# A change to a kernel

A Trainium2 kernel in raw Bass. Each change is traced through the code before it is run; then its result is given, and at the end why.

## The inputs

From the reference program:

~~~python
D_MODEL = 1024
BATCH = 1
SEQ = 256
DEPTH = 2
HEAD_DIM = 64
MOBA_HEADS = 8
MOBA_BLOCK = 256
MOBA_TOPK = 3
SB_HEADS = 8
MLA_HEADS = 8
MLA_Q_LORA = 256
MLA_KV_LORA = 128
MLA_NOPE = 64
MLA_ROPE = 32
MLA_V = 64
MLA_QK = MLA_NOPE + MLA_ROPE
ROPE_THETA = 500000.0
PARTIAL_ROT = HEAD_DIM // 4
Q_BLOCK = 128
D_FF = 2816
N_BRANCH = 3
BRANCH_W = 512
N_SUB = 3
EPS = 1e-6
MOBA_W = MOBA_HEADS * HEAD_DIM
SB_W = SB_HEADS * HEAD_DIM
SPLIT_1 = 3 * MOBA_W
SPLIT_2 = SPLIT_1 + 3 * SB_W
SPLIT_3 = SPLIT_2 + MLA_Q_LORA
SPLIT_4 = SPLIT_3 + MLA_KV_LORA
SPLIT_5 = SPLIT_4 + MLA_ROPE
N_IN = SPLIT_5 + N_BRANCH * D_MODEL
ROPE_THETA_2 = 10000.0
NORM_EPS = 1e-6
BIG = 1e9
NSA_HEADS = 8
NSA_KV_GROUPS = 2
NSA_HEADS_PER_GROUP = NSA_HEADS // NSA_KV_GROUPS
CMP_BLOCK = 32
CMP_STRIDE = 16
CMP_HIDDEN = 256
SLC_BLOCK = 64
SLC_TOPK = 16
WINDOW = 512
NSA_WIDTH = NSA_HEADS * HEAD_DIM
NSA_KV_WIDTH = NSA_KV_GROUPS * HEAD_DIM
DIFF_HEADS = 4
DIFF_QK_WIDTH = DIFF_HEADS * 2 * HEAD_DIM
def setup_inputs(seed=0):
    out = dict(first_inputs(seed))
    for name, value in second_inputs(seed + 1).items():
        if name != "x":
            out[name + "_2"] = value
    return out
def setup_inputs(seed=0):
    import zlib
    import numpy as np
    out = dict(_drawn_inputs(seed))
    spreads = {}
    factors = {'mla_q_norm': 4.281,
     'cmp_pos_k_2': 25.289,
     'cmp_k_w2_2': 2.675,
     'cmp_pos_v_2': 5.178,
     'diff_lq1_2': 4.712,
     'diff_lk1_2': 8.0,
     'diff_lq2_2': 3.483,
     'diff_lk2_2': 8.0,
     'diff_subln_2': 4.208,
     'sgu_norm_2': 8.0,
     'b_merge_2': 8.0,
     'sgu_b_2': 3.443,
     'ffn_norm_2': 2.92}
    for name, (base, spread) in spreads.items():
        noise = np.random.default_rng([zlib.crc32(name.encode()), seed]).standard_normal(out[name].shape)
        drawn = base * np.exp(spread * noise) if base else spread * noise
        out[name] = __import__('jax').numpy.asarray(drawn.astype(out[name].dtype))
    for name, factor in factors.items():
        out[name] = (out[name] * factor).astype(out[name].dtype)
    return out
~~~

## The kernel

This version passes the check below. Parts that the changes do not touch are left out, as marked.

~~~python
import math
from collections import Counter
from contextlib import ExitStack, contextmanager
import numpy as np
import concourse.bass as bass
from concourse import mybir
F32 = mybir.dt.float32
F32R = mybir.dt.float32r
I32 = mybir.dt.int32
ALU = mybir.AluOpType
ACT = mybir.ActivationFunctionType
AX = mybir.AxisListType
P = 128
S = 256
D = 1024
KD = D // P
DEPTH = 2
FF = 2816
HD = 64
HEADS = 8
NJ = FF // 256
TW = 2048
RING = 3
EPS = 1e-6
NEG = -1e30
MLA_NOPE, MLA_ROPE = 64, 32
MLA_QK = MLA_NOPE + MLA_ROPE
C_CMP, N_CMP = 32, (S - 32) // 16 + 1
G = 2
FFN_TILES = 3 * NJ
MIX1_TILES = 39
MIX2_TILES = 42
B1_TILES = 2 * FFN_TILES + MIX1_TILES
B2_TILES = MIX2_TILES + FFN_TILES
N_TILES = DEPTH * (B1_TILES + B2_TILES)
# ... lines 36 to 39 left out
for _name, _w in [("ident", 128), ("inv1024", 128), ("negmask", 256), ("cmask", 30), ("cmask01", 30),
                  ("invf", 1), ("rsign", 1), ("eps", 1), ("lam_init", 4)]:
    CONSTS[_name] = (_at, _at + _w)
    _at += _w
N_CONST = _at
# ... lines 45 to 58 stand in the diff
N_BLOCK2 = _at
PAR1 = {}
_at = 0
for _name, _w in [("ada_b", 72), ("norm_pre", 24), ("norm_post", 24), ("b_gate", 24), ("q_norm", 2), ("kv_norm", 1)]:
    PAR1[_name] = (_at, _at + _w)
# ... lines 64 to 76 stand in the diff
    "bsq_ready": 12,
# ... lines 78 to 87 left out
LAYER2 = {
    "a_ready": 11, "aux_out": 5, "aux_ready": 5, "cl_ready": 1, "cp_ready": 1, "cs_ready": 1, "ct_out": 1,
    "ct_ready": 2, "cx_ready": 1, "e_ready": 24, "fills": 32, "g_chunks": 11, "gates": 12, "gh_pre": 1,
    "gh_ready": 1, "gl_ready": 1, "gu_free": 11, "gb_ready": 11, "ga_ready": 11, "ub_ready": 11, "ua_ready": 11, "h_ready": 16, "hi_ready": 75, "hx_ready": 2,
# ... lines 92 to 98 stand in the diff
    "xsq_ready": 2,
# ... lines 100 to 105 left out
            "raw_full2": 2, "sil_ready": 2, "tile_used": 6}
ADA_BESIDE_1 = {"ada_used": 6, "ada_full0": 3, "ada_full1": 3}
ADA_BESIDE_2 = {"ada_used": 4, "ada_full0": 2, "ada_full1": 2}
class Tally:
    def __init__(self, eng, sems):
        self.eng, self.sems, self.n, self.loops = eng, sems, Counter(), []
    def value(self, name, n):
        v = n * UNIT.get(name, 1)
        for turn, per in self.loops:
            if per.get(name):
                v = turn * (per[name] * UNIT.get(name, 1)) + v
        return v
    def counts(self, name):
        self.n[name] += 1
        return self.sems[name], UNIT.get(name, 1)
    def next(self, name, k=1):
        self.n[name] += k
        return self.sems[name], self.value(name, self.n[name])
    def nth(self, name, n):
        assert n >= 1, (name, n)
        return self.sems[name], self.value(name, n)
    @contextmanager
    def loop(self, count, per):
        before = Counter(self.n)
        with self.eng.Fori(0, count) as turn:
            self.loops.append((turn, per))
            yield turn
            self.loops.pop()
        for name in set(self.n) | set(per):
            made = self.n[name] - before[name]
            assert made in (0, per.get(name, 0)), (name, made)
            if made or not self.loops:
                self.n[name] = before[name] + per.get(name, 0) * count
def build(nc, w, ada, xin, cin, posin, const_in, block1_in, par1_in, block2_in, norms2_in, final_in, out):
    ctx = ExitStack()
    with ctx:
        def sb(name, shape, dt=F32):
            return ctx.enter_context(nc.sbuf_tensor(name, [P] + list(shape), dt))
        raw = sb("raw", [RING, TW])
# ... lines 145 to 156 left out
        merged = sb("merged", [KD, S])
        set_a = sb("set_a", [20, S])
        set_b = sb("set_b", [12, S])
# ... lines 160 to 162 left out
        rstd = sb("rstd", [2, S])
        tables = sb("tables", [4, S])
        tables2 = sb("tables2", [2, S])
        const = sb("const", [N_CONST])
# ... lines 167 to 190 left out
        ps = ctx.enter_context(nc.psum_tensor("ps", [P, 8, 512], F32))
# ... lines 192 to 194 left out
        def c1(name):
            a, b = BLOCK1[name]
            return blk[:, a:b]
        def c2(name):
            a, b = BLOCK2[name]
            return blk[:, a:b]
# ... lines 201 to 209 left out
        H_BANK = (6, 7, 0, 1)
# ... lines 211 to 215 left out
        names = ["raw_full0", "raw_full1", "raw_full2", "hi_ready", "lo_ready", "tile_used",
                 "ada_full0", "ada_full1", "ada_used", "c_ready", "block1_over", "gt_ready", "first_used",
# ... lines 218 to 224 stand in the diff
                 "kr_ready", "m_free", "mh_ready", "ml_ready",
                 "aux_ready", "aux_out", "xb_ready", "cl_ready", "cs_ready", "cx_ready", "cp_ready",
                 "ct_ready", "ct_out", "rstd_ready", "vsum_ready", "ug_ready", "vr_ready", "oh_ready", "ol_ready",
# ... lines 228 to 230 left out
        sems = {n: ctx.enter_context(nc.semaphore(n)) for n in names}
# ... lines 232 to 253 left out
        def k_sb(h, lo, hi):
            return set_b[64 * (h % 2):64 * (h % 2) + 64, 4 + h // 2, lo:hi]
        def q_mla(h, lo, hi):
# ... lines 257 to 262 stand in the diff
        gs = ff[:, :, :]
        a32 = ff[:, 2:4, :]
        last_gates = set_b[:, 0:4, :]
# ... lines 266 to 324 left out
        def _(sp):
            sp.dma_start(cact[:, :], cin.partition_broadcast(P)).then_inc(s_c, 16)
            for i in (0, 3):
                sp.dma_start(first_ada[i], ada[i]).then_inc(s_first[i], 16)
            sp.dma_start(raw[:, 0, :], w[0]).then_inc(sems["raw_full0"], 16)
            for i in (6, 9, 12):
                sp.dma_start(first_ada[i], ada[i]).then_inc(s_first[i], 16)
            for i in (13, 14, 15):
                sp.wait_ge(sems["first_used"], i - 10)
                sp.dma_start(first_ada[i], ada[i]).then_inc(s_first[i], 16)
# ... lines 335 to 345 stand in the diff
                sp.dma_start(out[:, t, at], res[:, t, at]).then_inc(s_out, 16)
            sp.wait_ge(s_out, 64)
        @block.tensor
        def _(pe):
            T = Tally(pe, sems)
            mm = nc.tensor.matmul
            free6 = [None]
            fresh_h = [False]
            def blocks(out_ap, pairs, start=True, stop=True, skip=False):
                last = None
                for i, (sh, sl, mh, ml) in enumerate(pairs):
                    first, end = i == 0, i == len(pairs) - 1
# ... lines 358 to 361 left out
            def tile():
                slot = T.n["lo_ready"] % RING
                pe.wait_ge(*T.next("lo_ready"))
                return slot
            def wait_bank6():
                if free6[0]:
                    pe.wait_ge(*T.nth(*free6[0]))
# ... lines 369 to 374 left out
            def features(bank, slot, width=256, nk=KD, chunks=2):
# ... lines 376 to 399 left out
            def project(kind):
                slot = tile()
                bank = open_fill()
                last = features(bank, slot) if kind == "features" else tokens(bank, slot)
                last.then_inc(*T.counts("tile_used"))
# ... lines 405 to 407 left out
            def turn_rows():
                for t in range(2):
                    for c_ in range(2):
                        pe.wait_ge(*T.next("u1_ready" if (t, c_) == (1, 0) else "u_ready"))
                        for m in range(4 * c_, 4 * c_ + 4):
                            at = (m % 2) * S + t * P
# ... lines 414 to 417 left out
            def gate_row(i):
# ... lines 419 to 421 left out
                                               modf[:, i, 16 + m:17 + m].broadcast_to([P, P]), ident)
# ... lines 423 to 435 stand in the diff
                free6[0] = ("aux_out", T.n["aux_ready"])
            def scores(ins, units):
                k = T.n["s_ready"]
# ... lines 439 to 441 left out
                for lo, hi, at in ((0, 128, slice(0, 128)), (128, 256, slice(128, 384))):
                    for i, u in enumerate(units):
                        last = mm(ps[:, (k + i) % 2, at], ins.q(u, lo, hi), ins.k(u, 0, hi), start=True, stop=True)
                        if lo:
                            last.then_inc(*T.counts("s_ready"))
            def turn(ins, u):
# ... lines 448 to 453 left out
                src = bufB[:, 0 if ins.fused else u % 2, :]
# ... lines 455 to 470 left out
            def weigh(ins, u, ready, before=lambda u: None):
                if u % ins.pair_units == 0:
                    open_pair()
                pe.wait_ge(*T.next(ready, 2))
                units = (u, u + 1)
                o = [ps[a:b, 3, 0:S] for a, b in (ins.rows(i) for i in units)]
                first = ins.pair_units == 2 or u % 4 == 0
                for i in range(2):
                    emit = before(units[i])
                    if emit:
                        emit(o[i])
                        first = False
# ... lines 483 to 555 left out
            def output_projection(gate=None):
# ... lines 557 to 567 left out
                pe.wait_ge(*T.nth("pj_out", T.n["fills"]))
# ... lines 569 to 630 left out
            with T.loop(DEPTH, LAYER1):
# ... lines 632 to 634 left out
                free6[0] = None
# ... lines 636 to 650 stand in the diff
                    elif s < 6:
                        project("tokens")
                    elif s == 6:
                        project("features")
                    elif s == 7:
                        slot = tile()
# ... lines 657 to 664 stand in the diff
                        bank = open_fill()
# ... lines 666 to 672 left out
                        mm(stat[:, 0, :], c1("inv256"), sq[:, 1, :], start=False, stop=True)
                        mm(stat[:, 1, :], c1("inv128"), sq[:, 2, :], start=True, stop=True)\
                            .then_inc(*T.counts("stat_ready"))
# ... lines 676 to 683 stand in the diff
                        for i in range(4):
                            bank = open_fill()
                            for j in range(2):
                                col = (2 * i + j) * MLA_QK
                                last = blocks(ps[0:96, bank, j * S:(j + 1) * S],
                                              [(whi[:, slot, k * 768 + col:k * 768 + col + MLA_QK],
                                                wlo[:, slot, k * 768 + col:k * 768 + col + MLA_QK],
# ... lines 691 to 698 stand in the diff
                            bank = open_fill()
                            for j in range(2):
                                col = (2 * i + j) * P
                                last = blocks(ps[:, bank, j * S:(j + 1) * S],
# ... lines 703 to 710 stand in the diff
                                  for w_ in (whi, wlo)]
                            last = blocks(ps[:, bank, :],
# ... lines 713 to 727 stand in the diff
                        if s % 3 == 2:
# ... lines 729 to 742 left out
            with T.loop(DEPTH, LAYER2) as layer:
# ... lines 744 to 762 stand in the diff
                def gates_by_token():
                    for t in range(2):
                        last = mm(ps[:, 6, t * 32:t * 32 + 24], gT[0:24, t * P:(t + 1) * P],
# ... lines 766 to 780 left out
                def hidden_by_feature(kind):
                    pe.wait_ge(*T.nth("pj_out", T.n["fills"] - 1))
# ... lines 783 to 816 left out
                for h in range(HEADS):
# ... lines 818 to 820 left out
                                                   cmpl[:, i * N_CMP:(i + 1) * N_CMP], ident)
# ... lines 822 to 832 stand in the diff
                        project("features")
                    elif s in (9, 11, 13, 15):
                        merge_gate()
                def compressed(u):
# ... lines 837 to 839 left out
                    return lambda o: mm(o, vcm[0:N_CMP, h // 4, :], pcT[:, 2 * h:2 * h + 2, :]
                                        .rearrange("p a t -> p (a t)"), start=True, stop=False,
                                        skip_group_check=True)
# ... lines 843 to 857 stand in the diff
                wait_bank6()
# ... lines 859 to 872 left out
                last.then_inc(*T.counts("sg_ready"))
# ... lines 874 to 886 left out
        def _(act):
            T = Tally(act, sems)
            A = nc.scalar.activation
            def split_high():
                k = T.n["hi_ready"]
                slot = k % RING
                act.wait_ge(*T.next(f"raw_full{slot}"))
                if k - (RING - 1) >= 1:
                    act.wait_ge(*T.nth("tile_used", k - (RING - 1)))
                A(whi[:, slot, :], raw[:, slot, :], ACT.Copy).then_inc(*T.counts("hi_ready"))
# ... lines 897 to 905 left out
            def taken(rows=P):
                bank = 4 + T.n["pj_out"] % 2
                return ps[0:rows, bank, :]
# ... lines 909 to 911 left out
            def squares(src, n, ready, dst=None):
                for j in range(n // 2):
                    if ready:
                        act.wait_ge(*T.next(ready))
# ... lines 916 to 921 left out
            def root(n=1, bank=6):
# ... lines 923 to 925 left out
                A(rstd[:, 0:n, :], rstd[:, 0:n, :], ACT.Exp, scale=-0.5).then_inc(*T.counts("rstd_ready"))
# ... lines 927 to 933 left out
            def row_root(sums, t, col, dst, ready, after=None):
# ... lines 935 to 939 left out
                A(dst[:, t:t + 1], part[:, col:col + 1], ACT.Exp, scale=-0.5).then_inc(*ready)
# ... lines 941 to 973 left out
            def sublayer_begin(gain, shift=None, new_gain=True):
                if new_gain:
                    act.wait_ge(*T.next("mods_ready"))
                for m in range(KD):
                    if m % 2 == 0:
                        act.wait_ge(*T.next("tr_ready"))
                    src = ps[:, H_BANK[m // 2], m % 2 * S:(m % 2 + 1) * S]
# ... lines 981 to 998 left out
            def turned(ins, u, o0):
# ... lines 1000 to 1148 left out
                    act.wait_ge(sems["raw_full1"], 16)
# ... lines 1150 to 1213 left out
            with T.loop(DEPTH, LAYER2) as layer:
# ... lines 1215 to 1282 left out
                def beside_diff(s):
# ... lines 1284 to 1286 left out
                    elif s in (3, 4, 6, 8):
                        half = s // 6
# ... lines 1289 to 1333 left out
        def _(v):
            T = Tally(v, sems)
            tt, ts, stt = nc.vector.tensor_tensor, nc.vector.tensor_scalar, nc.vector.scalar_tensor_tensor
            def over(ap, n, axis=1):
                shape = list(ap.shape)
                shape.insert(axis, n)
                return ap.unsqueeze(axis).broadcast_to(shape)
# ... lines 1341 to 1349 left out
                if T.n["lo_ready"] < T.n["tile_used"] + RING:
# ... lines 1351 to 1355 left out
            def ada_unit(out_ap):
                slot = T.n["ada_used"] % 2
                v.wait_ge(*T.next(f"ada_full{slot}"))
                nc.vector.tensor_tensor_reduce(adat[:, slot, :], adat[:, slot, :], cact[:, :], 1.0, 0.0,
                                               ALU.mult, ALU.add, out_ap).then_inc(*T.counts("ada_used"))
# ... lines 1361 to 1377 left out
            def root():
                v.wait_ge(*T.next("rstd_ready"))
# ... lines 1380 to 1384 left out
            def add_result(t, ready):
                v.drain()
                v.wait_ge(*T.next(ready))
# ... lines 1388 to 1434 left out
            def new_gain():
# ... lines 1436 to 1449 stand in the diff
                if u >= 2:
# ... lines 1451 to 1495 left out
            def sticks(n, beside):
                w0 = T.n["w_ready"]
                for s in range(HEADS + 3):
# ... lines 1499 to 1510 left out
                    if 1 <= s <= HEADS:
                        u = s - 1
                        v.wait_ge(*T.next("l_ready"))
                        stt(out=bufB[:, u % 2, :], in0=bufA[:, u % 2, :], scalar=0.0, in1=bufB[:, u % 2, :],
                            op0=ALU.max, op1=ALU.add).then_inc(*T.counts("sp_ready"))
# ... lines 1516 to 1571 left out
            def ffn(ada_units=0, ada_if=None, after=lambda: None, more=None, plain=False):
# ... lines 1573 to 1577 left out
                def ada(step, turn=None, count=ada_units):
                    def units():
# ... lines 1580 to 1582 left out
                        at = 16 + 3 * step if ada_units == 3 else 2 * (step - 2)
                        if turn is not None:
                            at = turn * (2 * ada_units) + at
# ... lines 1586 to 1595 left out
                def gate_up():
# ... lines 1597 to 1599 left out
                    tt(gate_sum, gate_sum, ps[:, 4:6, 0:S], ALU.add).then_inc(*T.counts("ga_ready"))
# ... lines 1601 to 1603 left out
                    tt(up_sum, up_sum, ps[:, 6:8, 0:S], ALU.add).then_inc(*T.counts("ua_ready"))
                    v.drain()
                    v.wait_ge(*T.next("sil_ready"))
                    tt(a32, gate_sum, up_sum, ALU.mult).then_inc(*T.counts("gu_free"))
# ... lines 1608 to 1674 left out
            cos1, sin1 = tables[:, 0, :], tables[:, 1, :]
            cosm, sinm = tables[64:96, 2, :], tables[64:96, 3, :]
            with T.loop(DEPTH, LAYER1) as layer:
# ... lines 1678 to 1682 left out
                ffn(ada_units=3, after=lambda: (gate_of(0, 0.5), new_gate(), shift_scale(1), new_gain()))
# ... lines 1684 to 1696 stand in the diff
                    if s < 8:
                        tile_done(False)
                        T.n["pj_out"] += 1
                        last_modulation(s)
# ... lines 1701 to 1707 stand in the diff
                        T.n["pj_out"] += 1
# ... lines 1709 to 1721 left out
                        if T.n["lo_ready"] < T.n["tile_used"] + RING:
# ... lines 1723 to 1726 left out
                            rope_q(0)
# ... lines 1728 to 1734 stand in the diff
                        T.n["pj_out"] += 6
# ... lines 1736 to 1755 left out
            cos2, sin2 = tables2[:, 0, :], tables2[:, 1, :]
            with T.loop(DEPTH, LAYER2) as layer:
                nc.vector.tensor_copy(norms2[:, :], norms2_all[:, bass.ds(layer * 16, 16)])
                nc.vector.tensor_copy(lam[:, 6:8], c("lam_init")[:, bass.ds(layer * 2, 2)])
                v.drain()
                new_gain()
# ... lines 1762 to 1767 stand in the diff
                                                          lv[:, 128 * i + 64:128 * i + 128], 1.0, 0.0,
                                                          ALU.mult, ALU.add, lam[:, i:i + 1])
# ... lines 1770 to 1780 stand in the diff
                        for half in range(2):
                            src = x2[:, kind, g, 16 * half:16 * half + 240].rearrange("p (n c) -> p c n", c=16)
                            dst = xb32[kind].rearrange("p (c g n) -> p c g n", g=G, n=N_CMP)[:, 8 * half:8 * half + 8, g, :]
# ... lines 1784 to 1788 left out
                tt(lam[:, 5:6], c2("subln"), lam[:, 7:8], ALU.mult)
# ... lines 1790 to 1801 stand in the diff
                l15 = cmpl.rearrange("p (a n) -> p a n", n=N_CMP)
# ... lines 1803 to 1808 left out
                tt(l15, l15, over(cml[:, 0, :], N_CMP, 2), ALU.subtract).then_inc(*T.counts("cs_ready"))
# ... lines 1810 to 1820 left out
                tt(l15, l15, over(cml[:, 2, :], N_CMP, 2), ALU.mult)
                v.drain()
# ... lines 1823 to 1832 stand in the diff
                def branch_gate(u):
# ... lines 1834 to 1844 left out
                tt(rsum[:, 0, :], esum[:, :, 0], esum[:, :, 1], ALU.add).then_inc(*T.counts("vsum_ready"))
# ... lines 1846 to 1861 left out
                v.wait_ge(*T.next("sg_ready"))
# ... lines 1863 to 1869 left out
                tt(set_b[:, 0:4, :], set_b[:, 0:4, :], u_act, ALU.mult).then_inc(*T.counts("gh_pre"))
# ... lines 1871 to 1891 left out
            for t in range(2):
                for c_ in range(2):
                    tt(res[:, t, side(c_)], unit_x[:, t, side(c_)], final_row[:, side(c_)], ALU.mult).then_inc(s_final, 1)
        @block.gpsimd
        def _(g):
# ... lines 1897 to 1899 left out
            g.dma_start(norms2_all[:, :], norms2_in[:, 0:16 * DEPTH]).then_inc(s_load, 16)
            g.wait_ge(sems["first_used"], 16)
            for i in range(2):
                g.dma_start(adat[:, i, :], ada[16 + i]).then_inc(sems[f"ada_full{i}"], 16)
# ... lines 1904 to 1906 left out
            with g.Fori(0, (ADA_UNITS - 16) // 2 - 1) as turn:
                for i in range(2):
                    g.wait_ge(sems["ada_used"], turn * 2 + i + 1)
                    g.dma_start(adat[:, i, :], ada[bass.ds(turn * 2 + (18 + i), 1), :, :]
                                .rearrange("a p n -> p (a n)")).then_inc(sems[f"ada_full{i}"], 16)
            g.wait_ge(sems["block1_over"], 1)
            for l in range(DEPTH):
                if l:
                    g.wait_ge(sems["mix_done"], l)
# ... lines 1916 to 1918 left out
                g.affine_select(out=wt, in_=wt, compare_op=ALU.is_ge, fill=0.0, base=0, pattern=[[0, 4], [1, P]],
                                channel_multiplier=-1).then_inc(sems["wt_ready"], 1)
            g.wait_ge(sems["mix_done"], DEPTH)
# ... lines 1922 to 1924 left out
def constants():
# ... lines 1926 to 1928 left out
    def put(into, table, name, value):
        a, b = table[name]
        into[:, a:b] = value
# ... lines 1932 to 1941 left out
    half = HD // 2
    inv = (f(10000.0) ** (-np.arange(half, dtype=f) / f(half))).astype(f)
    put(c, CONSTS, "invf", inv[i % half][:, None])
    put(c, CONSTS, "rsign", np.where(i % HD < half, -1.0, 1.0)[:, None])
# ... lines 1946 to 1958 stand in the diff
        ang = (np.arange(S, dtype=f)[:, None] * fr[None, :]).astype(f)
        cos, sin = np.cos(ang).astype(f).T, np.sin(ang).astype(f).T
        ct, st = np.ones((P, S), f), np.zeros((P, S), f)
        for p in range(P):
            q = p % size - start
            if 0 <= q < n_rot:
# ... lines 1965 to 1972 stand in the diff
    put(b1, BLOCK1, "inv128", 1.0 / 128)
    sbm = np.zeros((P, 384), f)
# ... lines 1975 to 1977 left out
    put(b1, BLOCK1, "negmask_sb", sbm)
# ... lines 1979 to 1985 stand in the diff
    k = wm.shape[0] // P
    return wm[:, c0:c0 + n].reshape(k, P, n).transpose(1, 0, 2).reshape(P, k * n)
def weight_tiles(inp):
    tiles = np.zeros((N_TILES, P, TW), np.float32)
    n = [0]
    def put(a):
        tiles[n[0], :, :a.shape[1]] = a
        n[0] += 1
# ... lines 1994 to 2007 left out
        for half in halves:
# ... lines 2009 to 2051 left out
        for half in range(2):
# ... lines 2053 to 2075 left out
def kernel(**inputs):
# ... lines 2077 to 2083 stand in the diff
        "norm_post": columns(inp["norm_post"][l]), "b_gate": columns(inp["mix_b_gate"][l]),
        "q_norm": columns(inp["mla_q_norm"][l]), "kv_norm": columns(inp["mla_kv_norm"][l])}) for l in range(DEPTH)], axis=1)
    block2 = []
# ... lines 2087 to 2093 stand in the diff
            "sgu_wT": inp["sgu_w_2"][l].transpose(2, 0, 1).reshape(P, 512),
            "w2k": np.concatenate([w2k, w2k], axis=2).reshape(P, 256),
# ... lines 2096 to 2113 left out
~~~

## The check

Each version is built for the chip and then run in the instruction-level simulator with its race detector on. The run must end, and the outputs must be finite and agree with the reference within bounds. A version can fail by a data race, a semaphore race, a deadlock, NaN or inf, wrong values, a read of memory that it has not written, or a refusal by the build. The simulator fills memory that was never written with NaN and refuses most reads of bytes that still belong to an earlier tile. The race detector takes semaphore waits and drains, with what follows from them, as order. Queue order serves between TensorE's matmuls and transposes, except in the row-tile case below; on another engine it does not order a compute instruction's write after an earlier compute instruction's read, whatever the distance. It also counts as data races, when nothing orders them, two engines on one PSUM bank and 32-partition quadrant, reads included; two matmuls from different row tiles of one tiling mode into one bank and quadrant; and two Pool instructions in which different Q7 cores both read or both write the same 16 partitions, the cores being counted from each operand's start partition. A wait on an engine's compute instruction covers its earlier compute instructions. Most reads of SBUF or PSUM bytes last written under another tensor's name are refused, padding included.

## Change 1, to the kernel above

~~~diff
--- before.py
+++ after.py
@@ -45,14 +45,14 @@
 N_MATRICES = CONSTS["invf"][0]
 BLOCK1 = {}
 _at = 0
-for _name, _w in [("perm_moba", 128), ("perm_mla", 128), ("neg_lower", 128), ("neg_ones", 128),
+for _name, _w in [("neg_lower", 128), ("neg_ones", 128),
                   ("inv256", 128), ("inv128", 128), ("negmask_sb", 384)]:
     BLOCK1[_name] = (_at, _at + _w)
     _at += _w
 N_BLOCK1 = _at
 BLOCK2 = {}
 _at = 0
-for _name, _w in [("perm_half", 128), ("inv128", 128), ("b_merge", 24), ("subln", 1), ("sgu_norm", 4),
+for _name, _w in [("inv128", 128), ("b_merge", 24), ("subln", 1), ("sgu_norm", 4),
                   ("lvec", 256), ("sgu_b", 512), ("sgu_wT", 512), ("w2k", 256), ("w2v", 128), ("pos", 32)]:
     BLOCK2[_name] = (_at, _at + _w)
     _at += _w
@@ -64,13 +64,15 @@
     _at += _w
 N_PAR1 = _at
 N_LOADS = 2
-UNIT = {"raw_full0": 16, "raw_full1": 16, "raw_full2": 16, "ada_full0": 16, "ada_full1": 16}
+UNIT = {"rot_in0": 64, "rot_in1": 64, "rot_in2": 64, "rot_in3": 64, "rot_kr": 32, "rot_mla0": 32, "rot_mla1": 32,
+        "rot_mla2": 32, "rot_mla3": 32, "raw_full0": 16, "raw_full1": 16, "raw_full2": 16, "ada_full0": 16, "ada_full1": 16}
 LAYER1 = {
     "a_ready": 22, "ada_full0": 36, "ada_full1": 36, "ada_used": 72, "arg_ready": 8, "e_ready": 16, "fills":
     37, "g_chunks": 22, "gates": 12, "gt_ready": 2, "gu_free": 22, "gb_ready": 22, "ga_ready": 22, "ub_ready": 22, "ua_ready": 22, "h_ready": 27, "hh_ready": 3, "hi_ready":
     105, "kr_ready": 1, "l_ready": 8, "lo_ready": 105, "m_free": 6, "merges": 6, "mh_ready": 2, "ml_ready": 2,
     "o_ready": 24, "p_ready": 16, "pairs": 12, "part_ready": 8, "pj_out": 37, "pt_ready": 16, "r_ready": 8,
-    "raw_full0": 35, "raw_full1": 35, "raw_full2": 35, "rope_done": 9, "rot_ready": 9, "rstd_ready": 1,
+    "raw_full0": 35, "raw_full1": 35, "raw_full2": 35, "rope_done": 9, "rot_in0": 1, "rot_in1": 1, "rot_in2": 1, "rot_in3": 1,
+    "rot_kr": 1, "rot_mla0": 1, "rot_mla1": 1, "rot_mla2": 1, "rot_mla3": 1, "rstd_ready": 1,
     "s_ready": 16, "sil_ready": 22, "sm_ready": 16, "sp_ready": 8, "sq_ready": 2, "stat_ready": 1,
     "bank_done": 8, "t2_ready": 27, "t_ready": 16, "tile_used": 105, "w_ready": 8, "x_ready": 9, "y_ready":
     12, "yhi_ready": 12, "z_ready": 8, "zm_ready": 8,
@@ -92,7 +94,7 @@
     "lam_exp": 1, "lam_pre": 1, "lo_ready": 75, "m_free": 6, "merges": 6, "mh_ready": 2, "mix_done": 1,
     "ml_ready": 2, "o_ready": 20, "odt_ready": 4, "oh_ready": 4, "ol_ready": 1, "p_ready": 20, "pairs": 8,
     "part_ready": 2, "pj_out": 32, "pt_ready": 20, "raw_full0": 25, "raw_full1": 25, "raw_full2": 25,
-    "rope_done": 8, "rot_ready": 8, "rstd_ready": 2, "s_ready": 24, "sg_ready": 1, "sil_ready": 11,
+    "rope_done": 8, "rot_in0": 2, "rot_in1": 2, "rot_in2": 2, "rot_in3": 2, "rstd_ready": 2, "s_ready": 24, "sg_ready": 1, "sil_ready": 11,
     "sm_ready": 24, "sq_ready": 2, "stat_ready": 2, "bank_done": 5, "t2_ready": 16, "t_ready": 20,
     "tile_used": 75, "ug_ready": 1, "vq_ready": 1, "vr_ready": 1, "vs_ready": 1, "vsum_ready": 1, "wt_ready":
     1, "x_ready": 6, "xb32_ready": 2, "xb_ready": 2, "y_ready": 8, "yhi_ready": 4,
@@ -218,7 +220,8 @@
                  "x_ready", "sq_ready", "bank_done", "bsq_ready", "ga_rms", "gb_rms", "xsq_ready", "x_rms", "u_ready", "u1_ready", "tr_ready",
                  "gcol_ready", "grow_out", "mods_ready", "stat_ready", "t2_ready", "hh_ready", "h_ready",
                  "sil_ready", "gu_free", "a_ready", "gb_ready", "ga_ready", "ub_ready", "ua_ready",
-                 "pj_out", "rot_ready", "rope_done",
+                 "pj_out", "rope_done", "rot_in0", "rot_in1", "rot_in2", "rot_in3", "rot_kr",
+                 "rot_mla0", "rot_mla1", "rot_mla2", "rot_mla3",
                  "s_ready", "sm_ready", "e_ready", "p_ready", "t_ready", "pt_ready", "o_ready",
                  "yhi_ready", "y_ready",
                  "z_ready", "zm_ready", "l_ready", "sp_ready", "r_ready", "arg_ready", "w_ready",
@@ -257,6 +260,10 @@
             return set_a[0:MLA_QK, h, lo:hi]
         def k_mla(h, lo, hi):
             return set_a[0:MLA_QK, 8 + h, lo:hi]
+        rot_k = [merged[:, 2 * i:2 * i + 2, :] for i in range(4)]
+        rot_kr = merged[64:96, 6, :]
+        rot_mla = [merged[64:96, 2 * i:2 * i + 2, :] for i in range(3)] + [rstd[64:96, :, :]]
+        rot_sb = [set_a[:, 16:18, :], set_a[:, 18:20, :], rstd[:, :, :], set_a[:, 16:18, :]]
         pos_in = bufC[:, 0, 0:S].bitcast(I32)
         cq_raw = set_a[:, 12:15, :]
         kr = merged[64:96, 7, :]
@@ -335,11 +342,64 @@
             for j, used in ((1, 2), (2, 15)):
                 sp.wait_ge(sems["first_used"], used)
                 sp.dma_start(raw[:, j, :], w[j]).then_inc(sems[f"raw_full{j}"], 16)
-            with sp.Fori(0, N_TILES // RING - 1) as turn:
+            T = Tally(sp, sems)
+            def load(at, j):
+                sp.dma_start(raw[:, j, :], w[bass.ds(at, 1), :, :].rearrange("a p n -> p (a n)"))\
+                    .then_inc(sems[f"raw_full{j}"], 16)
+            def load_ffn(first):
+                with sp.Fori(0, NJ) as turn:
+                    for j in range(RING):
+                        sp.wait_ge(sems["lo_ready"], first + turn * RING + j + 1)
+                        load(first + turn * RING + (RING + j), j)
+            def load_mixer(first, tiles, beside):
+                for k in range(tiles):
+                    sp.wait_ge(sems["lo_ready"], first + k + 1)
+                    load(first + (k + RING), k % RING)
+                    beside(k)
+            def exchange(dst, src, heads, half, ready):
+                for head in heads:
+                    for a, b in ((head, head + half), (head + half, head)):
+                        sp.dma_start(dst[a:a + half], src[b:b + half]).then_inc(sems[ready], 16)
+            def taken(n):
+                sp.wait_ge(*T.nth("pj_out", T.n["pj_out"] + n))
+            def beside_block1(k):
+                if 2 <= k <= 5:
+                    taken(k - 1)
+                    exchange(rot_k[k - 2], set_a[:, 2 * k - 4:2 * k - 2, :], (0, HD), HD // 8, f"rot_in{k - 2}")
+                elif k == 16:
+                    taken(15)
+                    exchange(rot_kr, kr, (0,), MLA_ROPE // 2, "rot_kr")
+                elif k == 18:
+                    for i in range(4):
+                        taken(17 + i)
+                        exchange(rot_mla[i], set_a[64:96, 2 * i:2 * i + 2, :], (0,), MLA_ROPE // 2, f"rot_mla{i}")
+            def beside_block2(k):
+                if k in (2, 3):
+                    i = k - 2
+                    taken(1 + i)
+                    exchange(set_a[:, 4 + 2 * i:6 + 2 * i, :], set_a[:, 2 * i:2 * i + 2, :], (0, HD), HD // 2, f"rot_in{i}")
+                elif k in (5, 6):
+                    i = k - 5
+                    taken(4 + 2 * i)
+                    exchange(rot_k[i], set_a[:, 8 + 2 * i:10 + 2 * i, :], (0, HD), HD // 2, f"rot_in{2 + i}")
+                elif k in (8, 13, 14, 15):
+                    i = (8, 13, 14, 15).index(k)
+                    taken((9, 12, 13, 14)[i])
+                    sp.wait_ge(*T.nth("rope_done", T.n["rope_done"] + (4, 4, 4, 5)[i]))
+                    exchange(rot_sb[i], set_b[:, 2 * i:2 * i + 2, :], (0, HD), HD // 2, f"rot_in{i}")
+            with T.loop(DEPTH, LAYER1) as layer:
+                load_ffn(layer * B1_TILES)
+                load_mixer(layer * B1_TILES + FFN_TILES, MIX1_TILES, beside_block1)
+                load_ffn(layer * B1_TILES + (FFN_TILES + MIX1_TILES))
+            with T.loop(DEPTH - 1, LAYER2) as layer:
+                load_mixer(layer * B2_TILES + DEPTH * B1_TILES, MIX2_TILES, beside_block2)
+                load_ffn(layer * B2_TILES + (DEPTH * B1_TILES + MIX2_TILES))
+            at = DEPTH * B1_TILES + (DEPTH - 1) * B2_TILES
+            load_mixer(at, MIX2_TILES, beside_block2)
+            with sp.Fori(0, NJ - 1) as turn:
                 for j in range(RING):
-                    sp.wait_ge(sems["lo_ready"], turn * RING + j + 1)
-                    sp.dma_start(raw[:, j, :], w[bass.ds(turn * RING + (RING + j), 1), :, :]
-                                 .rearrange("a p n -> p (a n)")).then_inc(sems[f"raw_full{j}"], 16)
+                    sp.wait_ge(sems["lo_ready"], turn * RING + (at + MIX2_TILES + j + 1))
+                    load(turn * RING + (at + MIX2_TILES + RING + j), j)
             for i in range(4):
                 t, at = i // 2, slice(i % 2 * 512, i % 2 * 512 + 512)
                 sp.wait_ge(s_final, i + 1)
@@ -423,13 +483,8 @@
                 last.then_inc(*T.counts("grow_out"))
             def wait_h(n):
                 pe.wait_ge(*T.next("h_ready", n))
-            def rotate(perm, src, out_ap):
-                wait_bank6()
-                k = T.n["rot_ready"]
-                if k >= 1:
-                    pe.wait_ge(*T.nth("rope_done", k))
-                mm(out_ap, perm, src, start=True, stop=True).then_inc(*T.counts("rot_ready"))
-                free6[0] = ("rope_done", T.n["rot_ready"])
+            def wait_ropes(n):
+                pe.wait_ge(*T.next("rope_done", n))
             def aux(emit):
                 wait_bank6()
                 emit().then_inc(*T.counts("aux_ready"))
@@ -636,15 +691,10 @@
                 pe.wait_ge(s_blk1, 32)
                 for i in range(4):
                     project("features")
-                    if i:
-                        pe.wait_ge(*T.nth("pj_out", T.n["fills"] - 1))
-                        rotate(c1("perm_moba"), set_a[:, 2 * i - 2:2 * i, :], ps[:, 6, :])
                 project("tokens")
-                pe.wait_ge(*T.nth("pj_out", T.n["fills"] - 1))
-                rotate(c1("perm_moba"), set_a[:, 6:8, :], ps[:, 6, :])
                 project("tokens")
                 pe.wait_ge(*T.nth("pj_out", T.n["fills"]))
-                pe.wait_ge(*T.nth("rope_done", T.n["rot_ready"]))
+                wait_ropes(4)
                 def beside_moba(s):
                     if s < 4:
                         project("features")
@@ -657,8 +707,6 @@
                         features(open_fill(), slot, width=128, chunks=1).then_inc(*T.counts("tile_used"))
                 attend(moba, beside_moba)
                 pe.wait_ge(*T.nth("pj_out", T.n["fills"]))
-                def rotate_q(i):
-                    rotate(c1("perm_mla")[64:96, 64:128], set_a[64:96, 2 * i:2 * i + 2, :], ps[64:128, 6, :])
                 def beside_sticks(s):
                     if s == 0:
                         slot = tile()
@@ -676,8 +724,6 @@
                         free6[0] = None
                     elif s in (1, 3, 6, 7):
                         merge_gate()
-                        if s == 3:
-                            rotate_q(0)
                     elif s == 2:
                         slot = tile()
                         wait_h(3)
@@ -691,8 +737,6 @@
                                                 smallhi[:, k * S:(k + 1) * S], smalllo[:, k * S:(k + 1) * S])
                                                for k in range(2)])
                             last.then_inc(*T.counts("tile_used" if i == 3 else "part_ready"))
-                        pe.wait_ge(*T.nth("pj_out", T.n["fills"] - 4))
-                        rotate(c1("perm_mla")[64:96, 64:128], kr, ps[64:128, 6, 0:S])
                     elif s == 4:
                         slot = tile()
                         for i in range(4):
@@ -703,8 +747,6 @@
                                               [(whi[:, slot, col:col + P], wlo[:, slot, col:col + P],
                                                 smallhi[:, 512:768], smalllo[:, 512:768])])
                             last.then_inc(*T.counts("part_ready"))
-                            if i == 1:
-                                rotate_q(1)
                         for t in range(2):
                             bank = open_fill()
                             wv = [w_[:, slot, 0:1024].rearrange("p (h c) -> p h c", c=P)[:, :, HD:P]
@@ -713,15 +755,12 @@
                                           [(smallhi[:, 512 + t * P:512 + (t + 1) * P],
                                             smalllo[:, 512 + t * P:512 + (t + 1) * P], wv[0], wv[1])])
                             last.then_inc(*T.counts("tile_used" if t == 1 else "part_ready"))
-                            rotate_q(2 + t)
                     elif s in (5, 8):
-                        if s == 5:
-                            wait_bank6()
                         merge_branch(0)
                 sticks(beside_sticks)
                 wait_pairs()
                 pe.wait_ge(*T.nth("pj_out", T.n["fills"]))
-                pe.wait_ge(*T.nth("rope_done", T.n["rot_ready"]))
+                wait_ropes(5)
                 pe.wait_ge(*T.next("kr_ready"))
                 def beside_mla(s):
                     if s < 6:
@@ -744,19 +783,12 @@
                 pe.wait_ge(s_blk2, layer * 16 + 16)
                 free6[0] = None
                 fresh_h[0] = True
-                project("features")
-                project("features")
-                pe.wait_ge(*T.nth("pj_out", T.n["fills"] - 1))
-                rotate(c2("perm_half"), set_a[:, 0:2, :], ps[:, 6, :])
-                project("features")
-                pe.wait_ge(*T.nth("pj_out", T.n["fills"] - 1))
-                rotate(c2("perm_half"), set_a[:, 2:4, :], ps[:, 6, :])
+                for i in range(3):
+                    project("features")
                 for i in range(2):
                     slot = tile()
                     features(open_fill(), slot, chunks=1).then_inc(*T.counts("part_ready"))
                     tokens(open_fill(), slot).then_inc(*T.counts("tile_used"))
-                    pe.wait_ge(*T.nth("pj_out", T.n["fills"] - 1))
-                    rotate(c2("perm_half"), set_a[:, 8 + 2 * i:10 + 2 * i, :], ps[:, 6, :])
                 slot = tile()
                 features(open_fill(), slot, width=128, chunks=1).then_inc(*T.counts("tile_used"))
                 pe.wait_ge(*T.nth("pj_out", T.n["fills"]))
@@ -822,11 +854,8 @@
                     if h % 4 == 3:
                         last.then_inc(*T.counts("ct_ready"))
                 pe.wait_ge(*T.nth("pj_out", T.n["fills"]))
-                pe.wait_ge(*T.nth("rope_done", T.n["rot_ready"]))
+                wait_ropes(4)
                 def beside_nsa(s):
-                    if s in (3, 5, 7, 9):
-                        i = (s - 3) // 2
-                        rotate(c2("perm_half"), set_b[:, 2 * i:2 * i + 2, :], ps[:, 6, :])
                     if s in (1, 3):
                         project("tokens")
                     elif s in (5, 7):
@@ -843,15 +872,13 @@
                 attend(nsa, beside_nsa, compressed, lambda: pe.wait_ge(*T.next("ct_out")))
                 pe.wait_ge(*T.nth("pj_out", T.n["fills"]))
                 wait_pairs()
-                pe.wait_ge(*T.nth("rope_done", T.n["rot_ready"]))
+                wait_ropes(4)
                 def beside_diff(s):
                     if s in (0, 2):
                         project("tokens")
                     elif s in (3, 4, 6, 8):
                         merge_gate()
                     elif s in (5, 9):
-                        if s == 5:
-                            wait_bank6()
                         merge_branch(0)
                 attend(diff, beside_diff)
                 merge_gate()
@@ -1436,14 +1463,13 @@
                 v.nop().then_inc(*T.counts("mods_ready"))
             def new_gate():
                 v.nop().then_inc(*T.counts("gcol_ready"))
-            def rope(dst, src, rot, cos, sin, scratch):
-                v.wait_ge(*T.next("rot_ready"))
-                tt(dst, src, cos, ALU.mult)
-                tt(scratch, rot, sin, ALU.mult)
-                v.drain()
-                tt(dst, dst, scratch, ALU.add).then_inc(*T.counts("rope_done"))
-                v.drain()
-            rot6 = ps[:, 6, :].rearrange("p (c s) -> p c s", c=2)
+            def rope(plain, turned, dst, cos, sin, ready):
+                v.wait_ge(*T.next(ready))
+                tt(turned, turned, sin, ALU.mult)
+                tt(plain, plain, cos, ALU.mult)
+                v.drain()
+                tt(dst, plain, turned, ALU.add).then_inc(*T.counts("rope_done"))
+                v.drain()
             def masks(ins, u, e0):
                 bank = T.n["s_ready"] % 2
                 v.wait_ge(*T.next("s_ready"))
@@ -1684,13 +1710,15 @@
                 sublayer_begin()
                 v.wait_ge(s_const, 16)
                 v.wait_ge(s_blk1, 32)
+                def rope_moba(i):
+                    x_ = set_a[:, 2 * i:2 * i + 2, :]
+                    rope(x_, rot_k[i], x_, over(cos1, 2), over(sin1, 2), f"rot_in{i}")
                 for i in range(4):
                     tile_done(False)
                     if i:
-                        rope(set_a[:, 2 * i - 2:2 * i, :], set_a[:, 2 * i - 2:2 * i, :], rot6, over(cos1, 2),
-                             over(sin1, 2), rstd[:, :, :])
+                        rope_moba(i - 1)
                 tile_done(False)
-                rope(set_a[:, 6:8, :], set_a[:, 6:8, :], rot6, over(cos1, 2), over(sin1, 2), rstd[:, :, :])
+                rope_moba(3)
                 tile_done(False)
                 T.n["pj_out"] += 6
                 def beside_moba(s):
@@ -1701,7 +1729,7 @@
                 attend(moba, 0, beside_moba)
                 def rope_q(i):
                     q_ = set_a[64:96, 2 * i:2 * i + 2, :]
-                    rope(q_, q_, rot6[64:96], over(cosm, 2), over(sinm, 2), rstd[64:96, :, :])
+                    rope(q_, rot_mla[i], q_, over(cosm, 2), over(sinm, 2), f"rot_mla{i}")
                 def beside_sticks(s):
                     if s == 0:
                         tile_done(False)
@@ -1728,7 +1756,7 @@
                     elif s == 2:
                         tile_done(False)
                         T.n["pj_out"] += 4
-                        rope(kr, kr, ps[64:96, 6, 0:S], cosm, sinm, rstd[64:96, 0, :])
+                        rope(kr, rot_kr, kr, cosm, sinm, "rot_kr")
                         nc.vector.tensor_copy(set_a[64:96, 8:16, :], over(kr, HEADS))\
                             .then_inc(*T.counts("kr_ready"))
                     elif s == 4:
@@ -1762,6 +1790,17 @@
                 sublayer_begin()
                 v.wait_ge(s_blk2, layer * 16 + 16)
                 ts(gate_b[:, 0:24], c2("b_merge"), 0.5, None, ALU.mult)
+                def rope_copy(i):
+                    v.wait_ge(*T.next(f"rot_in{i}"))
+                    turned, scaled = set_a[:, 4 + 2 * i:6 + 2 * i, :], rstd[:, :, :]
+                    tt(scaled, set_a[:, 2 * i:2 * i + 2, :], over(cos2, 2), ALU.mult)
+                    tt(turned, turned, over(sin2, 2), ALU.mult)
+                    v.drain()
+                    tt(turned, turned, scaled, ALU.add).then_inc(*T.counts("rope_done"))
+                    v.drain()
+                def rope_diff(i):
+                    x_ = set_b[:, 2 * i:2 * i + 2, :]
+                    rope(x_, rot_sb[i], x_, over(cos2, 2), over(sin2, 2), f"rot_in{i}")
                 lv = c2("lvec")
                 for i in range(2):
                     last = nc.vector.tensor_tensor_reduce(lv[:, 128 * i:128 * i + 64], lv[:, 128 * i:128 * i + 64],
@@ -1770,11 +1809,11 @@
                 last.then_inc(*T.counts("lam_pre"))
                 for i in range(2):
                     tile_done(False)
-                rope(set_a[:, 4:6, :], set_a[:, 0:2, :], rot6, over(cos2, 2), over(sin2, 2), rstd[:, :, :])
+                rope_copy(0)
                 tile_done()
                 T.n["pj_out"] += 3
                 v.wait_ge(*T.nth("pj_out", T.n["pj_out"]))
-                rope(set_a[:, 6:8, :], set_a[:, 2:4, :], rot6, over(cos2, 2), over(sin2, 2), rstd[:, :, :])
+                rope_copy(1)
                 for kind in range(2):
                     pos = c2("pos")[:, 16 * kind:16 * kind + 16]
                     for g in range(G):
@@ -1790,12 +1829,15 @@
                 for i in range(2):
                     tile_done(False)
                     k_ = set_a[:, 8 + 2 * i:10 + 2 * i, :]
-                    rope(k_, k_, rot6, over(cos2, 2), over(sin2, 2), rstd[:, :, :])
+                    rope(k_, rot_k[i], k_, over(cos2, 2), over(sin2, 2), f"rot_in{2 + i}")
                     v.wait_ge(*T.next("hx_ready"))
                     tt(xlo[i][:, 0:480], xb32[i], xhi[i][:, 0:480].bitcast(F32), ALU.subtract)\
                         .then_inc(*T.counts("xb_ready"))
                 for i in range(8):
                     tile_done(False)
+                    if i == 3:
+                        rope_diff(0)
+                rope_diff(1)
                 T.n["pj_out"] += 10
                 v.wait_ge(*T.next("cl_ready"))
                 l30 = cmpl.rearrange("p (h a) -> p h a", h=HEADS)
@@ -1823,10 +1865,10 @@
                 tt(l30, l30, over(c("cmask01"), HEADS), ALU.mult).then_inc(*T.counts("cp_ready"))
                 tile_done(False)
                 T.n["pj_out"] += 1
+                rope_diff(2)
                 def beside_nsa(s):
-                    if s in (3, 5, 7, 9):
-                        q_ = set_b[:, s - 3:s - 1, :]
-                        rope(q_, q_, rot6, over(cos2, 2), over(sin2, 2), rstd[:, :, :])
+                    if s == 3:
+                        rope_diff(3)
                     if s < 16 and s % 2:
                         tile_done(False)
                         T.n["pj_out"] += 1
@@ -1946,13 +1988,6 @@
     put(c, CONSTS, "lam_init", np.array([v for l in range(DEPTH)
                                          for v in (0.8 - 0.6 * math.exp(-0.3 * l), 1 - (0.8 - 0.6 * math.exp(-0.3 * l)))]))
     b1 = np.zeros((P, N_BLOCK1 + 4 * S), f)
-    def swap(size, start, halfrot):
-        m = np.zeros((P, P), f)
-        for p in range(P):
-            q = p % size - start
-            if 0 <= q < 2 * halfrot:
-                m[p + halfrot if q < halfrot else p - halfrot, p] = 1.0
-        return m
     def rotation(n_rot, size, start):
         h = n_rot // 2
         fr = np.power(f(500000.0), -np.arange(0, n_rot, 2, dtype=f) / f(n_rot)).astype(f)
@@ -1965,8 +2000,6 @@
                 ct[p] = cos[q % h]
                 st[p] = -sin[q % h] if q < h else sin[q % h]
         return ct, st
-    put(b1, BLOCK1, "perm_moba", swap(HD, 0, HD // 8))
-    put(b1, BLOCK1, "perm_mla", swap(P, MLA_NOPE, MLA_ROPE // 2))
     put(b1, BLOCK1, "neg_lower", np.where(i[:, None] >= i[None, :], -1.0, 0.0))
     put(b1, BLOCK1, "neg_ones", -1.0)
     put(b1, BLOCK1, "inv256", 1.0 / 256)
@@ -1979,7 +2012,7 @@
     ct, st = rotation(HD // 4, HD, 0)
     cm, sm = rotation(MLA_ROPE, P, MLA_NOPE)
     b1[:, N_BLOCK1:] = np.stack([ct, st, cm, sm], axis=1).reshape(P, 4 * S)
-    return c, b1, swap(HD, 0, half)
+    return c, b1
 def columns(vec):
     return np.asarray(vec).reshape(-1, P).T
 def slab(wm, c0, n=256):
@@ -2077,7 +2110,7 @@
     from concourse import bacc
     from concourse.bass_utils import run_bass_kernel_spmd
     inp = {k: np.asarray(v) for k, v in inputs.items()}
-    const, block1, perm_half = constants()
+    const, block1 = constants()
     ada = inp["ada_w"].reshape(DEPTH, D, 3 * ADA_PER_SUB, P).transpose(0, 2, 3, 1).reshape(ADA_UNITS, P, D)
     par1 = np.concatenate([pack(PAR1, N_PAR1, {
         "ada_b": columns(inp["ada_b"][l]), "norm_pre": columns(inp["norm_pre"][l]),
@@ -2087,7 +2120,7 @@
     for l in range(DEPTH):
         w2k = inp["cmp_k_w2_2"][l].reshape(2, P, HD).transpose(1, 0, 2)
         block2.append(pack(BLOCK2, N_BLOCK2, {
-            "perm_half": perm_half, "inv128": 1.0 / 128, "b_merge": columns(inp["b_merge_2"][l]),
+            "inv128": 1.0 / 128, "b_merge": columns(inp["b_merge_2"][l]),
             "subln": columns(inp["diff_subln_2"][l]), "sgu_norm": columns(inp["sgu_norm_2"][l]),
             "lvec": np.concatenate([inp[f"diff_{k}_2"][l] for k in ("lq1", "lk1", "lq2", "lk2")])[None, :],
             "sgu_b": inp["sgu_b_2"][l].reshape(1, 512),
~~~

### Trace

1. Hunks in order.
 - BLOCK1 and BLOCK2 lose the permutation matrices.
 - `UNIT`, `LAYER1`, `LAYER2` and `names` gain `rot_in0..3` (64), `rot_kr` and `rot_mla0..3` (32), and lose `rot_ready`.
 - New views `rot_k`, `rot_kr`, `rot_mla`, `rot_sb` lie on `merged`, `rstd` and `set_a[:, 16:20]`.
 - SP splits its one weight loop into FFN and mixer parts, with SBUF-to-SBUF `exchange` DMAs beside the mixer loads.
 - PE loses `rotate` (bank 6) and two `wait_bank6()`, and gains `wait_ropes`.
 - DVE's `rope` reads the exchanged copy; `rope_copy` and `rope_diff` are new, and the diff ropes move earlier.
 - The host drops `swap`.

2. Weight tiles. `FFN_TILES` = 33, `MIX1_TILES` = 39, B1 = 105, `MIX2_TILES` = 42, B2 = 75, N = 360. All are multiples of 3, so slot j stays tile mod 3. `load_ffn(0)` waits lo 1 and loads tile 3, and ends by loading tile 35 on lo 33. The mixer then loads 36 to 74, and the second FFN 75 to 107. At the end `at` = 285: the mixer loads 288 to 329, and ten trips load 330 to 359. Every tile is loaded once, none past 359.

3. Counts. `exchange` with heads (0, 64) issues 4 DMAs of 16 = 64; with one head, 32. Both match `UNIT`. In LAYER1 DVE makes 4 + 1 + 4 = 9 ropes and PE waits 4 + 5. In LAYER2 it makes 2 + 2 + 4 = 8 and PE waits 4 + 4. `rot_in0` is taken by `rope_copy(0)` and `rope_diff(0)`, hence 2; `rot_in2` by the first key rope and `rope_diff(2)`, likewise 2. SP never advances its counters inside a loop, so `made` is 0, and the loop's exit adds 37·2 to `pj_out`. All agree.

4. Are the fill numbers right in block 1? Fills 1 to 6 precede moba and 7 to 14 lie beside it; `kr` is fill 15. The total 37 is 14 + 1 + 4 + 4 + 2 + 12, so each merge gate also opens a fill. The gate at s=1 is 16, the MLA queries 17 to 20. `taken(15)` and `taken(17 + i)` fit. `taken(k - 1)` for k = 2..5 gives fills 1..4, which are `set_a[:, 0:8]`.

5. Does SP block a tile that DVE needs? At k=2 it waits lo `first + 3`, issues tile `first + 5`, then waits fill 1. DVE calls `rope_moba(0)` after its second `tile_done`; the guard `lo_ready < tile_used + RING` lets lo run up to three ahead, so lo 3 has been made, and tile 4 was issued at k=1. Last of the four: k=5 needs lo 6 and DVE has finished five tiles. For `kr`, k=16 needs lo 17, with tile 16 being the s=2 query tile; DVE has passed its `tile_done`. For k=18 lo 19 is needed while DVE at s=3 has finished tile 17. Each load is issued before `beside(k)`, so no cycle shows.

6. Block 2. Fills 1 and 2 at k=2, 3 feed `set_a[:, 4:8]`; fills 4 and 6 at k=5, 6 feed `rot_k`. These are the fills that the removed `fills - 1` waits named. For diff, k=8, 13, 14, 15 wait fills 9, 12, 13, 14. `rope_diff(0)` follows nine tiles, where lo has passed 9. `rope_diff(1)` follows thirteen, and k=13 needs lo 14, within the lead. Could ACT hold fill 12 behind DVE's `cs_ready`? ACT's lines there are left out; the printed lines show no such wait.

7. WAR on reused regions. `rot_sb[3]` is `rot_sb[0]`; SP waits `rope_done` base + 5, and the fifth rope is `rope_diff(0)`. `rot_sb[2]` is `rstd`, the scratch of both `rope_copy` calls; base + 4 covers them. `rot_mla[3]` is `rstd[64:96]`, read earlier by the normalisation; PE's `wait_h(3)` precedes the query fills, so `pj_out` 17 to 20 follow those reads. `kr` in `merged[64:96, 7]` overwrites `rot_k[3]` only after PE's `wait_ropes(4)`. Merges at s=5 come later on DVE than the four query ropes. The in-place writes of a source follow the full count of every DMA that reads it, and the Trainium skill's DMA page says that the full increment means all data landed.

8. Could two rounds on one semaphore mix? The second `rot_in0` round waits `rope_done` base + 4, hence after DVE passed the first; `rot_in3`'s second waits base + 5. Across layers `taken(1)` follows PE's work on DVE's new h. No early increments can fill a count.

9. Inside `rope`, both products precede `v.drain()`, the sum follows, and a second drain ends it. In `rope_copy` the unrotated source survives for the compressed branch, as before. Signs come from the tables, and the swap by 8, 16 or 32 partitions equals `swap`'s halfrot.

10. Who writes all the bytes that `rope_moba` reads? The moba exchange writes only partitions 0:16 and 64:80 of `rot_k[i]`, yet `tt(turned, turned, sin)` covers all 128. There sin is 0 and cos is 1, so any finite stale value gives the right answer, but a read of never-written bytes would fail. In layer 1 earlier writes left finite data in `merged`. In layer 0 start-up may be a writer: SP loads thirteen distinct `first_ada` buffers (later three reuse some) of 1024 floats. `raw` slots 1 and 2 and `adat`, by the `first_used` gates, appear to hold six, leaving about seven elsewhere; `merged` holds two. The list itself is left out, so neither reading is proved. The MLA and block 2 exchanges cover every partition read.

11. Bank 6 without its removed waits. In block 1 `stat` is read by ACT before `rstd_ready`, DVE's h and PE's `wait_h(3)`. In block 2 the earlier aux reads precede `ct_out`, which PE awaits in `attend(nsa, ...)`, if ACT makes both; its queue is strict FIFO by the Trainium skill's PSUM page, and a wait covers its earlier instructions. The aux emitter lines are partly left out.

12. Weighing. Indices, counts and orders close. The riskiest new access is DVE's read of `rot_k[i]` on partitions 16:64 in layer 0; zero sin closes it given finite bytes, which earlier writes probably supply. A read of never-written bytes is the main alternative, then a hang around fill 12. The forecast is a pass.

Verdict before the run: it passes the check (chance of passing: 66 in 100).

### Result

The version passed the check. It also gave the right result on a Trainium2 chip.

## Why change 1 passed

A near version failed with a semaphore race:

~~~text
SemaphoreRace: DVE (I-10648) waits for semaphore $139 rot_in >= 64, which can be met by SP (I-150) (incremented it to 16), SP (I-151) (incremented it to 32), SP (I-152) (incremented it to 48), SP (I-153) (incremented it to 64) and also by SP (I-165) (incremented it to 80), SP (I-166) (incremented it to 96), SP (I-167) (incremented it to 112), SP (I-168) (incremented it to 128): on hardware the wait may pass after either.
~~~

From that version to this one (the hunks that bear on the fault; 6 others are left out):

~~~diff
--- before.py
+++ after.py
@@ -65,5 +65,6 @@
 N_PAR1 = _at
 N_LOADS = 2
-UNIT = {"rot_in": 64, "rotm_in": 32, "raw_full0": 16, "raw_full1": 16, "raw_full2": 16, "ada_full0": 16, "ada_full1": 16}
+UNIT = {"rot_in0": 64, "rot_in1": 64, "rot_in2": 64, "rot_in3": 64, "rot_kr": 32, "rot_mla0": 32, "rot_mla1": 32,
+        "rot_mla2": 32, "rot_mla3": 32, "raw_full0": 16, "raw_full1": 16, "raw_full2": 16, "ada_full0": 16, "ada_full1": 16}
 LAYER1 = {
     "a_ready": 22, "ada_full0": 36, "ada_full1": 36, "ada_used": 72, "arg_ready": 8, "e_ready": 16, "fills":
@@ -71,5 +72,6 @@
     105, "kr_ready": 1, "l_ready": 8, "lo_ready": 105, "m_free": 6, "merges": 6, "mh_ready": 2, "ml_ready": 2,
     "o_ready": 24, "p_ready": 16, "pairs": 12, "part_ready": 8, "pj_out": 37, "pt_ready": 16, "r_ready": 8,
-    "raw_full0": 35, "raw_full1": 35, "raw_full2": 35, "rope_done": 9, "rot_in": 4, "rotm_in": 5, "rstd_ready": 1,
+    "raw_full0": 35, "raw_full1": 35, "raw_full2": 35, "rope_done": 9, "rot_in0": 1, "rot_in1": 1, "rot_in2": 1, "rot_in3": 1,
+    "rot_kr": 1, "rot_mla0": 1, "rot_mla1": 1, "rot_mla2": 1, "rot_mla3": 1, "rstd_ready": 1,
     "s_ready": 16, "sil_ready": 22, "sm_ready": 16, "sp_ready": 8, "sq_ready": 2, "stat_ready": 1,
     "bank_done": 8, "t2_ready": 27, "t_ready": 16, "tile_used": 105, "w_ready": 8, "x_ready": 9, "y_ready":
@@ -93,5 +95,5 @@
     "ml_ready": 2, "o_ready": 20, "odt_ready": 4, "oh_ready": 4, "ol_ready": 1, "p_ready": 20, "pairs": 8,
     "part_ready": 2, "pj_out": 32, "pt_ready": 20, "raw_full0": 25, "raw_full1": 25, "raw_full2": 25,
-    "rope_done": 8, "rot_in": 8, "rstd_ready": 2, "s_ready": 24, "sg_ready": 1, "sil_ready": 11,
+    "rope_done": 8, "rot_in0": 2, "rot_in1": 2, "rot_in2": 2, "rot_in3": 2, "rstd_ready": 2, "s_ready": 24, "sg_ready": 1, "sil_ready": 11,
     "sm_ready": 24, "sq_ready": 2, "stat_ready": 2, "bank_done": 5, "t2_ready": 16, "t_ready": 20,
     "tile_used": 75, "ug_ready": 1, "vq_ready": 1, "vr_ready": 1, "vs_ready": 1, "vsum_ready": 1, "wt_ready":
@@ -219,5 +221,6 @@
                  "gcol_ready", "grow_out", "mods_ready", "stat_ready", "t2_ready", "hh_ready", "h_ready",
                  "sil_ready", "gu_free", "a_ready", "gb_ready", "ga_ready", "ub_ready", "ua_ready",
-                 "pj_out", "rot_in", "rotm_in", "rope_done",
+                 "pj_out", "rope_done", "rot_in0", "rot_in1", "rot_in2", "rot_in3", "rot_kr",
+                 "rot_mla0", "rot_mla1", "rot_mla2", "rot_mla3",
                  "s_ready", "sm_ready", "e_ready", "p_ready", "t_ready", "pt_ready", "o_ready",
                  "yhi_ready", "y_ready",
@@ -363,27 +366,26 @@
                 if 2 <= k <= 5:
                     taken(k - 1)
-                    exchange(rot_moba[k - 2], set_a[:, 2 * k - 4:2 * k - 2, :], (0, HD), HD // 8, "rot_in")
+                    exchange(rot_k[k - 2], set_a[:, 2 * k - 4:2 * k - 2, :], (0, HD), HD // 8, f"rot_in{k - 2}")
                 elif k == 16:
                     taken(15)
-                    exchange(rot_kr, kr, (0,), MLA_ROPE // 2, "rotm_in")
+                    exchange(rot_kr, kr, (0,), MLA_ROPE // 2, "rot_kr")
                 elif k == 18:
                     for i in range(4):
                         taken(17 + i)
-                        exchange(rot_mla[i], set_a[64:96, 2 * i:2 * i + 2, :], (0,), MLA_ROPE // 2, "rotm_in")
+                        exchange(rot_mla[i], set_a[64:96, 2 * i:2 * i + 2, :], (0,), MLA_ROPE // 2, f"rot_mla{i}")
             def beside_block2(k):
                 if k in (2, 3):
                     i = k - 2
                     taken(1 + i)
-                    exchange(set_a[:, 4 + 2 * i:6 + 2 * i, :], set_a[:, 2 * i:2 * i + 2, :], (0, HD), HD // 2, "rot_in")
+                    exchange(set_a[:, 4 + 2 * i:6 + 2 * i, :], set_a[:, 2 * i:2 * i + 2, :], (0, HD), HD // 2, f"rot_in{i}")
                 elif k in (5, 6):
                     i = k - 5
                     taken(4 + 2 * i)
-                    exchange(rot_sb[i], set_a[:, 8 + 2 * i:10 + 2 * i, :], (0, HD), HD // 2, "rot_in")
+                    exchange(rot_k[i], set_a[:, 8 + 2 * i:10 + 2 * i, :], (0, HD), HD // 2, f"rot_in{2 + i}")
                 elif k in (8, 13, 14, 15):
                     i = (8, 13, 14, 15).index(k)
                     taken((9, 12, 13, 14)[i])
-                    if i == 0 or i == 1 or i == 3:
-                        sp.wait_ge(*T.nth("rope_done", T.n["rope_done"] + (3, 4, 0, 5)[i]))
-                    exchange(rot_sb[i], set_b[:, 2 * i:2 * i + 2, :], (0, HD), HD // 2, "rot_in")
+                    sp.wait_ge(*T.nth("rope_done", T.n["rope_done"] + (4, 4, 4, 5)[i]))
+                    exchange(rot_sb[i], set_b[:, 2 * i:2 * i + 2, :], (0, HD), HD // 2, f"rot_in{i}")
             with T.loop(DEPTH, LAYER1) as layer:
                 load_ffn(layer * B1_TILES)
@@ -1462,5 +1464,5 @@
             def new_gate():
                 v.nop().then_inc(*T.counts("gcol_ready"))
-            def rope(plain, turned, dst, cos, sin, ready="rot_in"):
+            def rope(plain, turned, dst, cos, sin, ready):
                 v.wait_ge(*T.next(ready))
                 tt(turned, turned, sin, ALU.mult)
@@ -1711,5 +1713,5 @@
                 def rope_moba(i):
                     x_ = set_a[:, 2 * i:2 * i + 2, :]
-                    rope(x_, rot_moba[i], x_, over(cos1, 2), over(sin1, 2))
+                    rope(x_, rot_k[i], x_, over(cos1, 2), over(sin1, 2), f"rot_in{i}")
                 for i in range(4):
                     tile_done(False)
~~~

The weakest place is the hand-over of exchanged halves from SP to DVE. SP issues four DMAs per two-head exchange (two where there is one head), and nothing it waits on between two of block 1's exchanges at k = 2 to 5 (`lo_ready`, then `taken(k - 1)`, a `pj_out` wait) follows DVE's wait on the previous one or that exchange's increments.

The near version counted these exchanges on one semaphore, `"rot_in": 64`. Its message says that DVE's wait for 64 can be met by SP I-150 to I-153 (16 to 64) and also by I-165 to I-168 (80 to 128). The second group is likely the next exchange, at k = 3. The rule comes from the message, and the Trainium skill's DMA page states the same hazard: two DMAs in flight on one semaphore can fill each other's count before the first has landed.

The version that passes gives each exchange of a block 1 layer its own name, `f"rot_in{k - 2}"`, `"rot_kr"`, `f"rot_mla{i}"`. A name is used again only after DVE has finished with it. In block 2 the second rounds wait `rope_done` at base + 4, 4, 4, 5, where the near version had `(3, 4, 0, 5)` with no wait at all for i = 2. Between layers the `pj_out` waits follow work that needs DVE's new `h`.

The trace in hindsight. Step 8 decided it: second rounds on `rot_in0` and `rot_in3` come after DVE passed the first, so no early increments can fill a count. The near version lacked that between its block 1 exchanges on `rot_in`.

Step 1 is false in part: `LAYER2` gains only `rot_in0` to `rot_in3`, and `UNIT` had no `rot_ready` to lose. Step 10 is false in "SP loads thirteen distinct `first_ada` buffers". SP's printed lines load eight indices: 0, 3, 6, 9, 12, then 13, 14, 15 behind `first_used`. Its conclusion about bytes in `merged` was a guess from left-out lines. The pass settles that the unexchanged partitions of `rot_k` read finite data in the run. It also settles step 6's doubt about a hang around fill 12.

Steps 4, 5, 6, 7 and 11 rested partly on left-out lines (`merge_gate`, `tile_done`, ACT, the `rope_q` calls, the aux emitters).

To carry over. When DMA exchanges replace compute steps, check for each completion semaphore that a later round cannot be issued before the consumer has passed its wait on the earlier round, or before the earlier round's increments have all been made. Otherwise, where the consumer waits for each exchange by itself, each exchange in flight needs a semaphore of its own.
